# A change to a kernel

A Trainium2 kernel in raw Bass. Each change is traced through the code before it is run; then its result is given, and at the end why.

## The inputs

From the reference program:

~~~python
D_MODEL = 1024
BATCH = 1
SEQ = 256
DEPTH = 1
CHUNK = 64
EPS = 1e-6
D_MIX = D_MODEL
D_A = D_MIX // 2
A_HEADS = 4
A_HEAD_DIM = D_A // A_HEADS
GMLP_BLOCK = 128
D_B = D_MIX - D_A
B_HEADS = 4
B_KEY_DIM = D_B // B_HEADS
B_VAL_DIM = D_B // B_HEADS
D_BK = B_HEADS * B_KEY_DIM
D_BV = B_HEADS * B_VAL_DIM
D_IN = 2 * D_A + 2 * D_BK + 2 * D_BV
N_GROUPS = 4
EXPERTS_PER_GROUP = 8
N_EXPERTS = N_GROUPS * EXPERTS_PER_GROUP
TOP_K_IN_GROUP = 2
D_EXPERT = D_MODEL // 2
MOE_BLOCK = 256
GRID_W = 64
HEAD_DIM = 64
NA_HEADS = 8
NA_WIN_H = 8
NA_WIN_W = 16
GQA_HEADS = 8
GQA_KV_HEADS = 2
Q_BLOCK = 128
ROPE_THETA = 10000.0
PEER_HEADS = 8
PEER_NKEYS = 128
PEER_EXPERTS = PEER_NKEYS * PEER_NKEYS
PEER_QDIM = 256
PEER_HALF = PEER_QDIM // 2
PEER_TOPK = 16
PEER_CHUNK = 128
NA_WIDTH = NA_HEADS * HEAD_DIM
GQA_Q_WIDTH = GQA_HEADS * HEAD_DIM
GQA_KV_WIDTH = GQA_KV_HEADS * HEAD_DIM
IN_WIDTH = sum(IN_SPLITS)
IN_SPLIT_POINTS = tuple(int(p) for p in np.cumsum(IN_SPLITS)[:-1])
def setup_inputs(seed=0):
    out = dict(first_inputs(seed))
    for name, value in second_inputs(seed + 1).items():
        if name != "x":
            out[name + "_2"] = value
    return out
def setup_inputs(seed=0):
    import zlib
    import numpy as np
    out = dict(_drawn_inputs(seed))
    spreads = {}
    factors = {'hgrn_lower_bounds': 3.159,
     'b_group_router': 8.0,
     'b_expert_router': 2.845,
     'gqa_q_norm_g_2': 3.775,
     'gqa_k_norm_g_2': 3.196}
    for name, (base, spread) in spreads.items():
        noise = np.random.default_rng([zlib.crc32(name.encode()), seed]).standard_normal(out[name].shape)
        drawn = base * np.exp(spread * noise) if base else spread * noise
        out[name] = jnp.asarray(drawn.astype(out[name].dtype))
    for name, factor in factors.items():
        out[name] = (out[name] * factor).astype(out[name].dtype)
    return out
~~~

## The kernel

This version passes the check below. Parts that the changes do not touch are left out, as marked.

~~~python
from contextlib import ExitStack
import numpy as np
import concourse.bass as bass
from concourse import mybir
F32 = mybir.dt.float32
F32R = mybir.dt.float32r
U32 = mybir.dt.uint32
I32 = mybir.dt.int32
ALU = mybir.AluOpType
ACT = mybir.ActivationFunctionType
AX_X = mybir.AxisListType.X
P = 128
T = 256
NT = T // P
D = 1024
KD = D // P
# ... lines 17 to 22 left out
N_EXPERTS = 32
PER_GROUP = N_EXPERTS // N_GROUPS
D_EXPERT = 512
SLOTS = 2 * T
BLOCK = 64
BLOCKS_MAX = T // BLOCK
SLOTS_PAD = SLOTS + T
NA_HEADS = 8
DH = 64
GRID_W = 64
KROWS = T // GRID_W
WIN_W = 16
RPB_H, RPB_W = 15, 31
RPB_ROWS = 2 * KROWS - 1
GQA_HEADS = 8
KV_HEADS = 2
N_QK = GQA_HEADS + KV_HEADS
SCALE = DH ** -0.5
PEER_HEADS = 8
NKEYS = 128
TOPK = 16
HP = 2 * PEER_HEADS
RING = 6
CHUNK_COLS = 4096
IN1_ORDER = (3, 2, 5, 4, 1, 0)
CH_OUT1 = 6
CH_MOE = CH_OUT1 + 2
CH_IN2 = CH_MOE + 3 * N_EXPERTS
IN2_COLS = [(1536, 512), (2048, 256), (0, 512), (512, 512), (1024, 512),
            (2304, 512), (2816, 512), (3328, 512), (3840, 512)]
CH_PROJ = CH_IN2 + len(IN2_COLS)
# ... lines 54 to 62 stand in the diff
WIDTH = {CH_IN2 + i: cols for i, (_, cols) in enumerate(IN2_COLS)}
SPLIT_IN2 = 6
SPLIT_PROJ = SPLIT_IN2 + len(IN2_COLS)
SPLIT_OUT2 = SPLIT_PROJ + 2
HK = PEER_HEADS * TOPK
UNITS = NT * PEER_HEADS
PICKS = UNITS * TOPK
TILE_PICKS = PICKS // NT
ROWS_HELD = 11
DIAGS = 4
ROUTED_AHEAD = 2
QUERIES = ([(0, (0,)), (1, (0, 1)), (0, (1,))] + [(a, (0, 1)) for a in range(2, PEER_HEADS)])
QUERIED_AHEAD = 4
PAIR = [(0, 0), (0, 1), (0, 2), (1, 0), (1, 1), (1, 2)]
PAIRS = N_EXPERTS // 2
CONST_PARTS = [("ident", P), ("iota", SLOTS), ("window", GRID_W), ("cos", NT * DH), ("sin", NT * DH),
               ("causal", P), ("scanmask", T), ("before", P), ("ones", P), ("group", N_EXPERTS), ("first_key", N_EXPERTS), ("pair_key", N_EXPERTS // 2)]
PARAM_PARTS = [("gain1", KD), ("vgain", HEADS), ("lb0", HEADS), ("lb1", HEADS), ("ogain", HEADS),
               ("gain2", KD), ("gain12", KD), ("gain22", KD), ("gainf", KD)]
ROW_PARTS = [("qgain", DH), ("kgain", DH), ("b_s", HEADS * P), ("b_router", N_GROUPS + N_EXPERTS)]
def columns(parts):
    at, out = 0, {}
    for name, n in parts:
        out[name] = (at, at + n)
        at += n
    return out, at
CONST_AT, CONST_N = columns(CONST_PARTS)
PARAM_AT, PARAM_N = columns(PARAM_PARTS)
ROW_AT, ROW_N = columns(ROW_PARTS)
def constants():
    c = np.zeros((P, CONST_N), np.float32)
# ... lines 94 to 96 left out
    p = np.arange(P)
    put("ident", np.eye(P))
    put("causal", (p[:, None] <= p[None, :]) & (p[:, None] // CHUNK == p[None, :] // CHUNK))
    put("scanmask", np.broadcast_to(np.arange(T) % CHUNK != 0, (P, T)))
    put("iota", np.broadcast_to(np.arange(SLOTS), (P, SLOTS)))
# ... lines 102 to 104 left out
    start = np.clip(col - WIN_W // 2, 0, GRID_W - WIN_W)
    key = np.arange(GRID_W)
    inside = (key[None, :] >= start[:, None]) & (key[None, :] < start[:, None] + WIN_W)
    put("window", np.where(inside, 0.0, BIG))
    sec, nf = DH // 2, DH // 4
    t = np.arange(T)
    inv = np.float32(10000.0) ** (-np.arange(nf, dtype=np.float32) / np.float32(nf))
    ang_r = (t // GRID_W).astype(np.float32)[:, None] * inv[None, :]
    ang_c = (t % GRID_W).astype(np.float32)[:, None] * inv[None, :]
    cos = np.concatenate([np.cos(ang_r), np.cos(ang_r), np.cos(ang_c), np.cos(ang_c)], 1)
    sin = np.concatenate([-np.sin(ang_r), np.sin(ang_r), -np.sin(ang_c), np.sin(ang_c)], 1)
    put("cos", cos.reshape(NT, P, DH).transpose(1, 0, 2).reshape(P, NT * DH))
    put("sin", sin.reshape(NT, P, DH).transpose(1, 0, 2).reshape(P, NT * DH))
    put("group", np.broadcast_to(np.arange(N_EXPERTS) // PER_GROUP, (P, N_EXPERTS)))
    put("first_key", np.broadcast_to(np.arange(N_EXPERTS) * BLOCK, (P, N_EXPERTS)))
    put("pair_key", np.arange(N_EXPERTS // 2)[None, :] * 2 * BLOCK + p[:, None])
    return c
def build(nc, dram, out):
    with ExitStack() as ctx:
# ... lines 124 to 131 left out
        ARENA = 229344 - 176 * 1024
        ACTS = ARENA + RING * 16384
        def at(name, shape, offset, dt=F32):
            return nc.alloc_sbuf_tensor_at(name, shape, dt, offset=offset)
        def acts(name, shape, kib, dt=F32):
            return at(name, shape, ACTS + int(kib * 1024), dt)
        H_AT = place[0]
        h = keep("h", [P, NT, D])
        NT_AT = place[0]
        nT = keep("nT", [P, KD, T])
        param = keep("param", [P, PARAM_N])
        rows_qk = keep("rows_qk", [P, ROW_AT["b_s"][0]])
        stat_ss = keep("stat_ss", [P, NT])
        stat_ms = keep("stat_ms", [P, NT])
        stat_sd = keep("stat_sd", [P, NT])
        stat_warm = keep("stat_warm", [P, NT])
        stat_rs = keep("stat_rs", [P, NT])
        stat_ss2 = keep("stat_ss2", [P, NT])
        stat_rs1 = keep("stat_rs1", [P, NT])
        raw_scale = keep("raw_scale", [P, NT])
        gain_both = keep("gain_both", [P, KD])
        const = keep("const", [P, CONST_N])
        DEAD_AT = place[0] - 4 * (CONST_N - CONST_AT["causal"][0])
        rows = keep("rows", [P, ROW_N - ROW_AT["b_s"][0]])
        w_router = keep("w_router", [P, KD, N_GROUPS + N_EXPERTS])
        def c(name):
            a, b = CONST_AT[name]
            return const[:, a:b]
        def pr(name, i):
            a = PARAM_AT[name][0]
            return param[:, a + i:a + i + 1]
        def prs(name):
            a, b = PARAM_AT[name]
            return param[:, a:b]
        def row(name):
            a, b = ROW_AT[name]
            first = ROW_AT["b_s"][0]
# ... lines 169 to 174 stand in the diff
        def ring_rest8(s):
            return ring_rest[s][:, :].rearrange("p (k f) -> p k f", k=8)
        def ring4(s):
            return ring[s][:, :].rearrange("p (k f) -> p k f", k=4)
        half_lead1 = [at(f"half_lead1{b}", [P, CHUNK_COLS // 2], ARENA + 16384 * IN1_SLOTS + 8192 * b, F32R) for b in range(2)]
        half_lead2 = [at(f"half_lead2{b}", [P, CHUNK_COLS // 2], ARENA + 16384 * LEAD_SLOT + 8192 * b, F32R) for b in range(2)]
        nT_hi1 = at("nT_hi1", [P, KD, T], ARENA + 16384 * (IN1_SLOTS + 1), F32R)
        nT_hi = at("nT_hi", [P, KD, T], DEAD_AT, F32R)
        nT_lo = at("nT_lo", [P, KD, T], NT_AT, F32R)
        raw_hi = acts("raw_hi", [P, KD, T], 44, F32R)
        raw_lo = acts("raw_lo", [P, KD, T], 8, F32R)
        xhat = acts("xhat", [P, NT, D], 0)
        x_turn = acts("x_turn", [P, NT, D], 68)
        squares4 = acts("squares4", [P, 2 * NT, D], 20)
        mixT = acts("mixT", [P, 8, T], 0)
        hF = acts("hF", [P, HEADS, T], 8)
        hK = acts("hK", [P, HEADS, T], 12)
        hB = acts("hB", [P, HEADS, T], 16)
        hD1 = acts("hD1", [P, HEADS, T], 20)
        hD2 = acts("hD2", [P, HEADS, T], 24)
        hEB = acts("hEB", [P, HEADS, T], 28)
        hQ = acts("hQ", [P, HEADS, T], 32)
        hQE = acts("hQE", [P, HEADS, T], 36)
        hQO = acts("hQO", [P, HEADS, T], 40)
        hI = acts("hI", [P, NT, 512], 44)
        hKL = acts("hKL", [P, NT, HEADS, P], 48)
        hSC = acts("hSC", [P, NT, HEADS, P], 52)
        hS = acts("hS", [P, N_CHUNKS - 1, HEADS, P], 56)
        hG = acts("hG", [P, HEADS, T], 62)
        mU = acts("mU", [P, HEADS, T], 66)
# ... lines 205 to 221 left out
        xs = acts("xs", [P, KD, SLOTS_PAD], 20)
        x_blk = [acts(f"x_blk{j}", [P, KD, BLOCK], 4 + 2 * j) for j in range(2)]
        hid = [acts(f"hid{j}", [P, D_EXPERT], 44 + 2 * j) for j in range(2)]
        hT = [acts(f"hT{j}", [P, 4, BLOCK], 48 + j) for j in range(2)]
# ... lines 226 to 231 left out
        y_many = acts("y_many", [BLOCK, D], 12)
# ... lines 233 to 265 left out
        y_sorted = nc.dram_tensor("y_sorted", (SLOTS_PAD, D), F32, kind="Internal").ap()
        QK = N_QK * DH
        sga = acts("sga", [P, KD, T], 0)
# ... lines 269 to 277 left out
        sg_hi = acts("sg_hi", [P, KD, T], 52, F32R)
        sg_lo = acts("sg_lo", [P, KD, T], 60, F32R)
# ... lines 280 to 282 left out
        sgb = acts("sgb", [P, KD, T], 44)
# ... lines 284 to 288 left out
        rpb_wide = nc.dram_tensor("rpb_wide", (GRID_W, NA_HEADS, RPB_ROWS, GRID_W), F32, kind="Internal").ap()
# ... lines 290 to 316 left out
        row_of = at("row_of", [P, PICKS], DEAD_AT, U32)
        gates = at("gates", [P, PICKS], DEAD_AT + 1024)
        dots = at("dots", [P, PICKS], DEAD_AT + 2048)
        gelus = at("gelus", [P, PICKS], DEAD_AT + 3072)
        hidden = at("hidden", [P, PICKS], DEAD_AT + 4096)
        diags = [at(f"diags{b}", [P, P], DEAD_AT + 5120 + 512 * b) for b in range(DIAGS)]
        OUT2_LAST = BLOCK2_SLOTS[(CH_OUT2 + 1 - CH_IN2) % len(BLOCK2_SLOTS)]
        WQ_FIRST = BLOCK2_SLOTS[(CH_WQ - CH_IN2) % len(BLOCK2_SLOTS)]
        ROWS_AT = ([ACTS + 8192 * b for b in range(5)] + [ARENA + 16384 * OUT2_LAST + 8192 * b for b in range(2)]
                   + [ARENA + 16384 * LEAD_SLOT + 8192 * b for b in range(2)] + [ARENA + 16384 * WQ_FIRST + 8192 * b for b in range(2)])
        held = [at(f"held{b}", [P, 2 * D], ROWS_AT[b]) for b in range(ROWS_HELD)]
        gain_f = at("gain_f", [P, D], NT_AT)
        assert DEAD_AT + 4 * KD * T <= qk_ss_at
        assert place[0] <= ARENA
# ... lines 331 to 338 left out
        ring_full = [sem(f"ring_full{s}") for s in range(RING)]
# ... lines 340 to 402 left out
        w_used = sem("w_used")
# ... lines 404 to 455 left out
        keys_in = sem("keys_in")
        query_done = sem("query_done")
        gain22_in = sem("gain22_in")
        q_ready = sem("q_ready")
        score_done = sem("score_done")
        score_ready = sem("score_ready")
        gained = sem("gained")
        row_turned = sem("row_turned")
        scale_ready = sem("scale_ready")
        x_row_ready = sem("x_row_ready")
        row_of_ready = sem("row_of_ready")
        best_ready = sem("best_ready")
        best_exp = sem("best_exp")
        gates_ready = sem("gates_ready")
        row_full = [sem(f"row_full{b}") for b in range(ROWS_HELD)]
        dot_done = sem("dot_done")
        diag_ready = sem("diag_ready")
        row_used = sem("row_used")
        final_in = sem("final_in")
        out_ready = sem("out_ready")
        def chain(eng, s):
            n = [0]
            def link(ins):
                n[0] += 1
                ins.then_inc(s, 1)
                eng.wait_ge(s, n[0])
            return link
        def slot_of(n):
            if n < CH_MOE:
                return n % IN1_SLOTS
# ... lines 486 to 493 stand in the diff
            if n < CH_OUT1:
                return proj_done, 2 * (n + 1)
            if n < CH_MOE:
                return out1_done, 2 * (n - CH_OUT1 + 1)
            if n < CH_IN2:
                pair, i = divmod(n - CH_MOE, RING)
                j, kind = PAIR[i]
                if kind == 2:
                    return down_done, 2 * (2 * pair + j + 1)
                return w_used, 2 * (2 * pair + j) + kind + 1
            if n < CH_PROJ:
                i = n - CH_IN2
                return (p2_done, (2, 3, 5, 7, 9)[i]) if i < 5 else (gate2_done, 2 * (i - 4))
            if n < CH_OUT2:
                return branch_done, 6 + 2 * (n - CH_PROJ)
            if n < CH_WQ:
                return out2_done, 2 * (n - CH_OUT2 + 1)
            return query_done, 4 * (n - CH_WQ + 1) + 2
        def quad(t):
            return t[:, :].rearrange("p (m n) -> p m n", m=4)
        def spread(ap, shape):
            return ap.broadcast_to(shape)
        H_COUNT = [0, 4, 8, 10, 14, 18]
        H_COUNT_0 = [0, 4, 7, 9, 14, 17]
        OTHER_TABLES = (2, 4, 5)
        def act_stats(act, n):
            if n in OTHER_TABLES:
                act.wait_ge(stat_root, n)
                act.activation(stat_warm[:, :], stat_sd[:, :], ACT.Sqrt)
            if n == 0:
# ... lines 524 to 582 left out
        def half_in(tiles, i, half):
            chunk, part = HALVES[i][half]
            return half_view(tiles[slot_of(chunk)], chunk, part)
        def half_lead(i, half):
            return half_view((half_lead1 if i < SPLIT_IN2 else half_lead2)[half], HALVES[i][half][0], 0)
        def act_half(act, i, half):
# ... lines 589 to 593 left out
            act.activation(half_lead(i, half), half_in(ring, i, half), ACT.Copy).then_inc(half_hi, 1)
        def pool_half(pool, i, half):
            pool.wait_ge(half_hi, 2 * i + half + 1)
            pool.tensor_tensor(half_in(ring_rest, i, half), half_in(ring, i, half),
                               half_lead(i, half).bitcast(F32), ALU.subtract).then_inc(half_rest, 1)
        def dve_half(dve, i, half):
            dve.wait_ge(half_hi, 2 * i + half + 1)
            dve.tensor_tensor(half_in(ring_rest, i, half), half_in(ring, i, half),
# ... lines 602 to 627 left out
        def pe_columns(pe, dst, s, m):
            for k in range(KD):
                last = pe.matmul(dst, ring8(s)[:, k, m * P:(m + 1) * P], nT[:, k, :],
                                 start=(k == 0), stop=(k == KD - 1))
            return last
        def pe_rows(pe, dst, s, t, width=512):
            w = ring[s][:, 0:KD * width].rearrange("p (k f) -> p k f", k=KD)
            for k in range(KD):
                last = pe.matmul(dst, nT[:, k, t * P:(t + 1) * P], w[:, k, :],
                                 start=(k == 0), stop=(k == KD - 1))
            return last
        def pair_fill(pair, i):
            return 16 * pair + landed(CH_MOE + i)
        W_SLOT = MOE_SLOTS
# ... lines 642 to 650 left out
        BRANCH_BANK = [(0, 1, 2, 3), (5, 6, 7, 4)]
        OUT2_BANK = [0, 1, 5, 6]
        block = ctx.enter_context(nc.Block())
        @block.sync
        def _(sp):
            def load(n, src, cols=CHUNK_COLS):
                if n >= IN1_SLOTS:
                    sp.wait_ge(*chunk_read(former(n)))
                sp.dma_start(ring[slot_of(n)][:, 0:cols], src).then_inc(ring_full[slot_of(n)], 16)
            sp.dma_start(h[:, :, :], dram["x"].rearrange("(t p) d -> p t d", p=P)).then_inc(x_in, 16)
            w_in = dram["w_in"]
            sp.dma_start(const[:, 0:P], dram["const"][:, 0:P]).then_inc(const_in, 16)
            sp.dma_start(param[:, :], dram["param"]).then_inc(const_in, 16)
            for n in range(2):
                load(n, w_in[IN1_ORDER[n]])
            sp.dma_start(const[:, P:], dram["const"][:, P:]).then_inc(rows_in, 16)
            first = ROW_AT["b_s"][0]
            sp.dma_start(rows_qk[:, :], dram["rows"][:, 0:first].broadcast_to([P, first])).then_inc(rows_in, 16)
            sp.dma_start(rows[:, :], dram["rows"][:, first:].broadcast_to([P, ROW_N - first])).then_inc(rows_in, 16)
            sp.dma_start(w_sT[:, :, :], dram["w_sT"].rearrange("j (g i) -> j g i", g=HEADS)).then_inc(ws_in, 16)
            sp.dma_start(w_router[:, :, 0:N_GROUPS],
                         dram["w_group_router"].rearrange("(k p) f -> p k f", p=P)).then_inc(rows_in, 16)
            sp.dma_start(w_router[:, :, N_GROUPS:],
                         dram["w_expert_router"].rearrange("(k p) f -> p k f", p=P)).then_inc(rows_in, 16)
            for n in range(2, 6):
                load(n, w_in[IN1_ORDER[n]])
            for n in range(2):
                load(CH_OUT1 + n, dram["w_out"][n])
            rpb = dram["rpb"]
            for i in range(RPB_ROWS):
# ... lines 681 to 709 stand in the diff
                first, width = IN2_COLS[i]
                load(CH_IN2 + i, dram["w_in_2"][:, KD * first:KD * (first + width)], KD * width)
            load_in2(0)
            sp.wait_ge(w_used, 2 * N_EXPERTS)
            sp.wait_ge(rpb_spread, 16 * RPB_ROWS)
            load_in2(1)
            for r in range(KROWS):
                t, lo = r // 2, (r % 2) * GRID_W
                first = KROWS - 1 - r
                sp.dma_start(rel_bias[lo:lo + GRID_W, t, :, :],
                             rpb_wide[:, :, first:first + KROWS, :].rearrange("c a k d -> c a (k d)")).then_inc(bias_in, 16)
            for i in range(2, len(IN2_COLS)):
                load_in2(i)
            for i, name in enumerate(("w_proj_a", "w_proj_b")):
                load(CH_PROJ + i, dram[name])
            for i in range(2):
                load(CH_OUT2 + i, dram["w_out_2"][i])
            for i in range(3):
                load(CH_WQ + i, dram["w_q"][i])
            sp.wait_ge(merged_ready, 4)
            sp.dma_start(keysT[:, :, :], dram["keysT"].rearrange("c (a n) -> c a n", n=NKEYS)).then_inc(keys_in, 16)
            sp.dma_start(gain22_row[:, :], dram["gain22_row"].broadcast_to([P, D])).then_inc(gain22_in, 16)
            load(CH_WQ + 3, dram["w_q"][3])
            sp.wait_ge(query_done, 2 * len(QUERIES))
            sp.dma_start(gain_f[:, :], dram["norm_f_g"].broadcast_to([P, D])).then_inc(final_in, 16)
            for t in range(NT):
                sp.wait_ge(out_ready, t + 1)
                sp.dma_start(out[t * P:(t + 1) * P, :], h[:, t, :]).then_inc(stored, 16)
            sp.wait_ge(stored, 16 * NT)
        @block.gpsimd
        def _(pool):
# ... lines 741 to 757 left out
            with pool.If(load_most > BLOCK):
                pool.wait_ge(xs_act, 4)
                pool.wait_ge(xs_dve, 4)
                def many_copies(e, peeled):
                    first = pool.value_load(starts_i[0:1, bass.ds(e, 1)], min_val=0, max_val=SLOTS)
                    for b in range(BLOCKS_MAX):
                        if b or not peeled:
                            pool.wait_ge(many_up, e * BLOCKS_MAX + b)
                        pool.tensor_copy(x_blk[0][:, :, :], xs[:, :, bass.ds(first + b * BLOCK, BLOCK)]).then_inc(x_ready, 1)
# ... lines 767 to 769 left out
            with pool.Else():
                def expert_input(e, j, peeled):
                    first = pool.value_load(starts_i[0:1, bass.ds(e, 1)], min_val=0, max_val=SLOTS)
                    if not peeled:
                        pool.wait_ge(w_used, 2 * e - 2)
# ... lines 775 to 777 left out
                    pool.tensor_copy(x_blk[j][:, :, :], xs[:, :, bass.ds(first, BLOCK)]).then_inc(x_ready, 1)
# ... lines 779 to 785 left out
            for i in range(PICKS):
# ... lines 787 to 791 left out
                elif b >= 9:
                    pool.wait_ge(*chunk_read(CH_WQ))
                pool.indirect_dma_start(held[b][:, :], None, dram["uv"],
                                        bass.IndirectOffsetOnAxis(ap=row_of[:, i:i + 1], axis=0)).then_inc(row_full[b], 16)
        @block.scalar
        def _(act):
# ... lines 798 to 890 left out
            with act.If(load_most > BLOCK):
                def many_scalar(e, peeled):
                    first = act.value_load(starts_i[0:1, bass.ds(e, 1)], min_val=0, max_val=SLOTS)
                    for b in range(BLOCKS_MAX):
                        n = e * BLOCKS_MAX + b
                        act.wait_ge(many_gate, n + 1)
                        act.activation(hid[0][0:BLOCK, :], bank[0][0:BLOCK, :], ACT.Silu).then_inc(sil_ready, 1)
                        act.wait_ge(hid_turned, n + 1)
                        act.activation(hT[0][:, :, :].rearrange("p f s -> p (f s)"), bank[4][:, 0:4 * BLOCK],
# ... lines 900 to 903 left out
                        act.activation(y_many[:, 0:512], bank[6][0:BLOCK, :], ACT.Copy).then_inc(y_act, 1)
                        act.wait_ge(y_act, n + 1)
                        act.wait_ge(y_dve, n + 1)
                        act.dma_start(y_sorted[bass.ds(first + b * BLOCK, BLOCK)], y_many[:, :]).then_inc(many_stored, 16)
# ... lines 908 to 919 left out
            with act.Else():
                def silu(e, j):
                    act.wait_ge(w_used, 2 * e + 2)
                    act.activation(hid[j][BLOCK:P, :], bank[j][0:BLOCK, :], ACT.Silu).then_inc(sil_ready, 1)
                def turned(e, j):
                    act.wait_ge(hid_turned, e + 1)
                    act.activation(hT[j][:, :, :].rearrange("p f s -> p (f s)"), bank[2][:, 0:4 * BLOCK],
                                   ACT.Copy).then_inc(hT_ready, 1)
                def copy_out(e, j, each=False):
                    act.wait_ge(down_done, 2 * e + 2)
                    for half in range(2):
                        last = act.activation(y_pair[j * BLOCK:(j + 1) * BLOCK, half * 512:(half + 1) * 512],
                                              bank[3][half * BLOCK:(half + 1) * BLOCK, :], ACT.Copy)
# ... lines 933 to 1120 left out
        def _(pe):
# ... lines 1122 to 1193 left out
            def out1(half, t, mixer):
                n = CH_OUT1 + half
                for k in range(HEADS * mixer, HEADS * mixer + HEADS):
                    last = pe.matmul(bank[OUT1_BANK[2 * half + t]][:, :], mixT[:, k, t * P:(t + 1) * P],
                                     ring8(slot_of(n))[:, k, :], start=(k == 0), stop=(k == 2 * HEADS - 1))
# ... lines 1199 to 1221 left out
            def router(part):
                pe.wait_ge(nT_act, ROUTER_TURN + part + 1)
                pe.wait_ge(nT_dve, ROUTER_TURN + part + 1)
                for t in range(NT):
                    for k in range(4 * part, 4 * part + 4):
                        last = pe.matmul(bank[6][:, t * 64:t * 64 + NE], nT[:, k, t * P:(t + 1) * P], w_router[:, k, :],
                                         start=(k == 0 and t == 0), stop=(k == KD - 1 and t == NT - 1))
                return last
            pe.wait_ge(rows_in, 80)
            turn_tile(0, 1, 1, ROUTER_ROW_BANK).then_inc(row_turned, 1)
            router(0)
            router(1).then_inc(router_done, 1)
            pe.wait_ge(assign_ready, 1)
            both = assigned[:, :, :].rearrange("p t e -> p (t e)")
            pe.matmul(bank[5][:, 0:64], c("before"), both, start=True, stop=True)
            pe.matmul(bank[5][:, 64:128], c("ones"), both, start=True, stop=True).then_inc(rank_done, 1)
            def gather(part):
                pe.wait_ge(pick_ready, NT * (part + 1))
                for rows_of in (xhat_lead, xhat_rest):
                    pe.wait_ge(*((xhat_lead_ready, NT) if rows_of is xhat_lead else (xhat_rest_ready, NT)))
                    for k in range(KD):
                        dst = bank[GATHER_BANK[part][k // 2]][:, (k % 2) * T:(k % 2 + 1) * T]
                        for t in range(NT):
                            last = pe.matmul(dst, rows_of[:, t, k * P:(k + 1) * P], pick_slot[:, t, part * T:(part + 1) * T],
                                             start=(rows_of is xhat_lead and t == 0 and k % 2 == 0),
                                             stop=(rows_of is xhat_rest and t == NT - 1 and k % 2 == 1))
                        if k % 2 and rows_of is xhat_rest:
                            last.then_inc(gather_done, 1)
            gather(0)
            pe.wait_ge(starts_ready, 1)
            load_most = pe.value_load(most_i[0:1, 0:1], min_val=0, max_val=T)
            pe.wait_ge(diag_built, 1)
            for i in range(4):
                for t in range(NT):
                    o = (i % 2) * T + t * P
                    last = pe.matmul(bank[4 + i // 2][:, o:o + P], c("ones"), diag[:, i, t, :], start=True, stop=True)
                if i % 2:
# ... lines 1259 to 1265 stand in the diff
                pe.matmul(dst[:, 0:BLOCK], hidden[part, 0:P], ident[part, part], start=True, stop=True)
                for f in range(1, 4):
                    last = pe.transpose(dst[:, f * BLOCK:(f + 1) * BLOCK], hidden[part, f * P:(f + 1) * P], ident[part, part])
                return last
            def expert_out(half, w, hidden_t):
                for f in range(4):
                    last = pe.matmul(bank[6 + half][0:BLOCK, :], hidden_t[:, f, :],
                                     ring4(w)[:, f, half * 512:(half + 1) * 512], start=(f == 0), stop=(f == 3))
                return last
            def expert_out_both(dst, w, hidden_t):
                for f in range(4):
                    for half in range(2):
                        last = pe.matmul(dst[half * BLOCK:(half + 1) * BLOCK, :], hidden_t[:, f, :],
                                         ring4(w)[:, f, half * 512:(half + 1) * 512], start=(f == 0), stop=(f == 3))
                return last
            with pe.If(load_most > BLOCK):
# ... lines 1282 to 1288 stand in the diff
                            pe.wait_ge(x_ready, n + 1)
                            expert_in(bank[0], w_g, x_blk[0]).then_inc(many_gate, 1)
                            expert_in(bank[2], w_u, x_blk[0]).then_inc(many_up, 1)
                            pe.wait_ge(hid_ready, n + 1)
                            expert_turn(bank[4], hid[0], slice(0, BLOCK)).then_inc(hid_turned, 1)
                            pe.wait_ge(hT_ready, n + 1)
                            if b or j or not peeled:
                                pe.wait_ge(y_act, n)
                                pe.wait_ge(y_dve, n)
                            for half in range(2):
                                expert_out(half, w_d, hT[0]).then_inc(many_down, 1)
                        pe.wait_ge(many_down, 2 * (2 * pair + j + 1) * BLOCKS_MAX)
                        pe.nop().then_inc(w_used, 2)
                        pe.nop().then_inc(down_done, 2)
                pe.wait_ge(rows_kept, 2)
                gather(1)
                pe.wait_ge(xs_act, 4)
                pe.wait_ge(xs_dve, 4)
                pe.wait_ge(many_picked, 2 * NT)
                for s in range(SLOTS // P):
                    for t in range(NT):
                        o = (s % 2) * T + t * P
                        last = pe.transpose(bank[4 + s // 2][:, o:o + P], pick_wt[:, t, s * P:(s + 1) * P], ident)
                    if s % 2:
                        last.then_inc(many_turned, 1)
                pe.wait_ge(many_weighted, 2)
                many_products(0, True)
                with pe.Fori(1, PAIRS) as pair:
                    many_products(pair, False)
                pe.nop().then_inc(combined, PAIRS - 1)
                pe.wait_ge(many_stored, 16 * N_EXPERTS * BLOCKS_MAX + 32)
                for b in range(2):
                    for use in range(4):
                        half, t = divmod(use, NT)
                        for s in (2 * b, 2 * b + 1):
                            last = pe.matmul(bank[4 + use][:, :], slot_wt[:, s, t * P:(t + 1) * P],
                                             y_rows[:, s, half * 512:(half + 1) * 512],
                                             start=(s == 0), stop=(s == SLOTS // P - 1))
                        if b:
                            last.then_inc(combined, 1)
            with pe.Else():
                def gate_and_up(e, pair, j, peeled):
# ... lines 1331 to 1342 stand in the diff
                        pe.wait_ge(hT_ready, e)
                    pe.wait_ge(hid_ready, e + 1)
                    expert_turn(bank[2], hid[j], slice(BLOCK, P)).then_inc(hid_turned, 1)
                def down(e, pair, j, first):
                    pe.wait_ge(ring_full[W_SLOT[3 * j + 2]], pair_fill(pair, 3 * j + 2))
                    pe.wait_ge(hT_ready, e + 1)
                    if not first:
                        pe.wait_ge(y_act, e)
                    expert_out_both(bank[3], W_SLOT[3 * j + 2], hT[j]).then_inc(down_done, 2)
                def combine(pair, first, last):
                    pe.wait_ge(share_ready, 2 * pair + 2)
                    pe.wait_ge(y_act, 2 * pair + 2)
                    for use in range(4):
                        if last and use == 2:
                            pe.wait_ge(y_act, N_EXPERTS + 1)
                        half, t = divmod(use, NT)
                        ins = pe.matmul(bank[4 + use][:, :], share[:, 0, t * P:(t + 1) * P], y_pair[:, half * 512:(half + 1) * 512],
                                        start=first, stop=last)
                        if last:
                            ins.then_inc(combined, 1)
                    if not last:
                        ins.then_inc(combined, 1)
                gate_and_up(0, 0, 0, True)
                turn(0, 0, True)
                gate_and_up(1, 0, 1, True)
                pe.wait_ge(rows_kept, 2)
                gather(1)
                down(0, 0, 0, True)
                turn(1, 1, False)
                for j in range(2):
                    gate_and_up(2 + j, 1, j, False)
                    down(1 + j, j, 1 - j, False)
# ... lines 1375 to 1379 left out
                with pe.Fori(2, PAIRS) as pair:
                    for j in range(2):
                        e = 2 * pair + j
                        gate_and_up(e, pair, j, False)
                        down(e - 1, pair - 1 + j, 1 - j, False)
# ... lines 1385 to 1387 left out
                down(N_EXPERTS - 1, PAIRS - 1, 1, False)
# ... lines 1389 to 1532 left out
            def query_part(j, e, ks):
                a, tiles = QUERIES[j]
                w = ring8(slot_of(CH_WQ + a // 2))
                m = 2 * (a % 2) + e
                tok = token_span(tiles)
                for k in ks:
                    last = pe.matmul(bank[QUERY_BANK[e]][:, tok], w[:, k, m * P:(m + 1) * P], nT[:, k, tok],
                                     start=(k == 0), stop=(k == KD - 1))
                return last
            def query(j):
                ring_wait(pe, CH_WQ + QUERIES[j][0] // 2)
                pe.wait_ge(q_ready, 2 * j)
                for e in range(2):
                    query_part(j, e, range(KD)).then_inc(query_done, 1)
# ... lines 1547 to 1565 left out
            for e in range(2):
                query_part(0, e, range(4, KD)).then_inc(query_done, 1)
# ... lines 1568 to 1589 left out
        def _(dve):
# ... lines 1591 to 1594 left out
            dve.tensor_copy(half_lead(0, 0), half_in(ring, 0, 0)).then_inc(half_hi, 1)
# ... lines 1596 to 1662 left out
            for g in range(HEADS):
                dve.wait_ge(mixed_done, g // 2 + 1)
                src = bank[7 if g < 2 else 4][:, (g % 2) * T:(g % 2 + 1) * T].rearrange("p (t i) -> p t i", t=NT)
                bias = spread(row("b_s")[:, g * P:(g + 1) * P].unsqueeze(1), [P, NT, P])
                dst = mixT[:, g, :].rearrange("p (t i) -> p t i", t=NT)
                link(dve.scalar_tensor_tensor(dst, src, pr("vgain", g), bias, ALU.mult, ALU.add))
# ... lines 1669 to 1779 left out
            for i in range(4):
                src = (slot_key, wt)[i // 2]
                for t in range(NT):
                    last = dve.tensor_scalar(diag[:, i, t, :], ident, src[:, i % 2, t:t + 1], None, ALU.mult)
# ... lines 1784 to 1795 left out
            with dve.If(load_most > BLOCK):
                gathered(1)
                dve.wait_ge(rows_kept, 2)
                def many_vector(e, peeled):
                    for b in range(BLOCKS_MAX):
# ... lines 1801 to 1803 left out
                        dve.tensor_tensor(hid[0][0:BLOCK, :], bank[2][0:BLOCK, :], hid[0][0:BLOCK, :], ALU.mult).then_inc(hid_ready, 1)
# ... lines 1805 to 1807 left out
                        dve.tensor_copy(y_many[:, 512:], bank[7][0:BLOCK, :]).then_inc(y_dve, 1)
# ... lines 1809 to 1818 left out
            with dve.Else():
                def product(e, j):
                    dve.wait_ge(w_used, 2 * e + 2)
                    dve.wait_ge(sil_ready, e + 1)
                    dve.tensor_tensor(hid[j][BLOCK:P, :], bank[j][BLOCK:P, :], hid[j][BLOCK:P, :], ALU.mult).then_inc(hid_ready, 1)
                def share_of(pair, first):
                    if not first:
                        dve.wait_ge(combined, pair)
                    dve.scalar_tensor_tensor(share[:, :, :].rearrange("p k t -> p (k t)"),
                                             key_rows[:, :, :].rearrange("p k t -> p (k t)"), c("pair_key")[:, bass.ds(pair, 1)],
# ... lines 1829 to 1845 left out
            dve.wait_ge(w_used, 2 * N_EXPERTS)
# ... lines 1847 to 1913 left out
            for t in range(NT):
                for i, (a, b) in enumerate(((0, GQA_HEADS), (GQA_HEADS, N_QK))):
                    src = qk[:, t, a * DH:b * DH].rearrange("p (a s e f) -> p (a s) e f", s=2, e=2, f=DH // 4)
                    dst = qk_rot[:, t, a * DH:b * DH].rearrange("p (a s e f) -> p (a s) e f", s=2, e=2, f=DH // 4)
                    for half in range(2):
                        table = spread(halves(sin_gain[:, i, t, :], half).unsqueeze(1), [P, b - a, 2, DH // 4])
                        last = dve.tensor_tensor(dst[:, :, half, :].rearrange("p (a s) f -> p a s f", s=2),
                                                 src[:, :, 1 - half, :].rearrange("p (a s) f -> p a s f", s=2), table, ALU.mult)
# ... lines 1922 to 2120 left out
                    if k == 7 and unit + ROUTED_AHEAD < UNITS:
                        route(unit + ROUTED_AHEAD)
                    if unit == PEER_HEADS and k == 6:
                        final_sum(0)
                    if unit == PEER_HEADS and k == 12:
                        final_out(0)
            final_sum(1)
            final_out(1)
        return locals()
def layouts(inputs):
    g = {k: np.asarray(v) for k, v in inputs.items()}
    def by_partition(w):
        n, rows, cols = w.shape
        return w.reshape(n, rows // P, P, cols).transpose(0, 2, 1, 3).reshape(n, P, -1)
    def by_chunk(w):
        return by_partition(w.reshape(D, -1, 512).transpose(1, 0, 2))
    def by_half(w):
        return np.concatenate([by_partition(w[:, :, c:c + 512])[0] for c in (0, 512)], axis=1)
    def across(a):
        return a.reshape(-1, P).T
    out = {
        "x": g["x"][0],
        "const": constants(),
        "param": np.concatenate([
            across(g["norm1_gain"][0]), across(g["gmlp_v_gain"][0]), across(g["hgrn_lower_bounds"][0]),
            across(g["hgrn_lower_bounds"][1]), across(g["hgrn_out_gain"][0]), across(g["norm2_gain"][0]),
            across(g["norm1_g_2"][0]), across(g["norm2_g_2"][0]), across(g["final_gain"])], axis=1),
        "rows": np.concatenate([g["gqa_q_norm_g_2"][0], g["gqa_k_norm_g_2"][0], g["gmlp_b_s"][0].reshape(-1),
                                g["b_group_router"][0], g["b_expert_router"][0]])[None],
        "w_in": by_chunk(g["w_in"][0]),
        "w_sT": g["gmlp_w_s"][0].transpose(2, 0, 1).reshape(P, HEADS * P),
# ... lines 2152 to 2159 stand in the diff
        "rpb": g["na_rpb_2"][0].reshape(-1),
        "w_proj_a": by_half(g["w_proj_a_2"]),
        "w_proj_b": by_half(g["w_proj_b_2"]),
        "w_out_2": by_chunk(g["w_out_2"][0]),
        "w_q": by_chunk(g["peer_w_q_2"][0]),
        "keysT": g["peer_sub_keys_2"][0].transpose(3, 0, 1, 2).reshape(P, HP * NKEYS),
        "uv": np.concatenate([g["peer_u_2"][0], g["peer_v_2"][0]], axis=1),
        "gain22_row": g["norm2_g_2"],
        "norm_f_g": g["norm_f_g_2"][None],
    }
    return {k: np.ascontiguousarray(v) for k, v in out.items()}
def kernel(**inputs):
    import concourse.bacc as bacc
    from concourse.bass_utils import run_bass_kernel_spmd
    arrays = layouts(inputs)
    nc = bacc.Bacc("TRN2", target_bir_lowering=False, num_devices=1)
    dram = {k: nc.dram_tensor(f"in_{k}", v.shape, mybir.dt.from_np(v.dtype), kind="ExternalInput").ap()
            for k, v in arrays.items()}
    out = nc.dram_tensor("out", (T, D), F32, kind="ExternalOutput").ap()
    build(nc, dram, out)
    r = run_bass_kernel_spmd(nc, [{f"in_{k}": v for k, v in arrays.items()}], core_ids=[0])
    return r.results[0]["out"].reshape(1, T, D)
~~~

## The check

Each version is built for the chip and then run in the instruction-level simulator with its race detector on. The run must end, and the outputs must be finite and agree with the reference within bounds. A version can fail by a data race, a semaphore race, a deadlock, NaN or inf, wrong values, a read of memory that it has not written, or a refusal by the build. The simulator fills memory that was never written with NaN and refuses most reads of bytes that still belong to an earlier tile. The race detector takes semaphore waits and drains, with what follows from them, as order. Queue order serves between TensorE's matmuls and transposes, except in the row-tile case below; on another engine it does not order a compute instruction's write after an earlier compute instruction's read, whatever the distance. It also counts as data races, when nothing orders them, two engines on one PSUM bank and 32-partition quadrant, reads included; two matmuls from different row tiles of one tiling mode into one bank and quadrant; and two Pool instructions in which different Q7 cores both read or both write the same 16 partitions, the cores being counted from each operand's start partition. A wait on an engine's compute instruction covers its earlier compute instructions. Most reads of SBUF or PSUM bytes last written under another tensor's name are refused, padding included.

## Change 1, to the kernel above

~~~diff
--- before.py
+++ after.py
@@ -54,9 +54,9 @@
 CH_OUT2 = CH_PROJ + 2
 CH_WQ = CH_OUT2 + 2
 CH_END = CH_WQ + 4
-MOE_SLOTS = (0, 1, 4, 5, 2, 3)
+MOE_SLOTS = (0, 1, 4, 2, 3, 5)
 LEAD_SLOT = 1
-BLOCK2_SLOTS = (0, 5, 2, 4, 3)
+BLOCK2_SLOTS = (0, 2, 3, 4, 5)
 IN1_SLOTS = 4
 HALVES = ([((n, 0), (n, 1)) for n in range(6)] + [((CH_IN2 + i, 0), (CH_IN2 + i, 1)) for i in range(len(IN2_COLS))]
           + [((CH_PROJ, c), (CH_PROJ + 1, c)) for c in range(2)] + [((CH_OUT2, k), (CH_OUT2 + 1, k)) for k in range(2)])
@@ -169,6 +169,11 @@
             return rows_qk[:, a:b] if b <= first else rows[:, a - first:b - first]
         ident = c("ident")
         ring = [at(f"ring{s}", [P, CHUNK_COLS], ARENA + 16384 * s) for s in range(RING)]
+        ring_pair = {s: at(f"ring_pair{s}", [P, 2 * CHUNK_COLS], ARENA + 16384 * s) for s in (MOE_SLOTS[0], MOE_SLOTS[3])}
+        def gate_up8(s):
+            if s in ring_pair:
+                return ring_pair[s][:, 0:CHUNK_COLS].rearrange("p (k f) -> p k f", k=8)
+            return ring_pair[s - 1][:, CHUNK_COLS:].rearrange("p (k f) -> p k f", k=8)
         def ring8(s):
             return ring[s][:, :].rearrange("p (k f) -> p k f", k=8)
         ring_rest = [at(f"ring_rest{s}", [P, CHUNK_COLS], ARENA + 16384 * s, F32R) for s in range(RING)]
@@ -486,8 +491,10 @@
             return MOE_SLOTS[(n - CH_MOE) % RING] if n < CH_IN2 else BLOCK2_SLOTS[(n - CH_IN2) % len(BLOCK2_SLOTS)]
         def former(n):
             return max([i for i in range(n) if slot_of(i) == slot_of(n)], default=CH_OUT1 - 1)
+        def with_gate(n):
+            return CH_MOE <= n < CH_IN2 and PAIR[(n - CH_MOE) % RING][1] == 1
         def landed(n):
-            return 16 * sum(slot_of(i) == slot_of(n) for i in range(n + 1))
+            return 16 * sum(slot_of(i) == slot_of(n) and not with_gate(i) for i in range(n + 1))
         def ring_wait(eng, n):
             eng.wait_ge(ring_full[slot_of(n)], landed(n))
         def chunk_read(n):
@@ -681,29 +688,35 @@
                 first = (RPB_H // 2 - (KROWS - 1) + i) * RPB_W + RPB_W // 2
                 src = bass.AP(rpb.tensor, first, [[RPB_H * RPB_W, NA_HEADS], [-1, GRID_W], [1, GRID_W]])
                 sp.dma_start(rpb_wide[:, :, i, :].rearrange("c a d -> a c d"), src).then_inc(rpb_spread, 16)
-            def expert_source(i, pair):
-                j, kind = PAIR[i]
-                w = dram[("w_gate", "w_up", "w_down")[kind]]
-                return w[bass.ds(2 * pair + j, 1)].rearrange("e p f -> p (e f)")
-            for i in (0, 1, 3, 2, 4, 5):
-                load(CH_MOE + i, expert_source(i, 0))
+            def gate_and_up(i, pair):
+                src = dram["w_gate_up"][bass.ds(2 * pair + PAIR[i][0], 1)].rearrange("e p f -> p (e f)")
+                sp.dma_start(ring_pair[W_SLOT[i]][:, :], src).then_inc(ring_full[W_SLOT[i]], 16)
+            def down(i, pair):
+                src = dram["w_down"][bass.ds(2 * pair + PAIR[i][0], 1)].rearrange("e p f -> p (e f)")
+                sp.dma_start(ring[W_SLOT[i]][:, :], src).then_inc(ring_full[W_SLOT[i]], 16)
+            for i in (0, 2, 5, 3):
+                sp.wait_ge(*chunk_read(former(CH_MOE + i)))
+                if i == 0 or i == 3:
+                    sp.wait_ge(*chunk_read(former(CH_MOE + i + 1)))
+                    gate_and_up(i, 0)
+                else:
+                    down(i, 0)
             sp.wait_ge(h_ready, 4)
             sp.dma_start(gain_row[:, :], dram["final_gain"].broadcast_to([P, D])).then_inc(gain_in, 16)
             def reload(i, pair):
                 j, kind = PAIR[i]
                 if kind == 2:
                     sp.wait_ge(down_done, 4 * pair + 2 * j - 2)
+                    down(i, pair)
                 else:
-                    sp.wait_ge(w_used, 4 * pair + 2 * j + kind - 3)
-                sp.dma_start(ring[W_SLOT[i]][:, :], expert_source(i, pair)).then_inc(ring_full[W_SLOT[i]], 16)
-            for i in (0, 1, 3, 4, 2):
+                    sp.wait_ge(w_used, 4 * pair + 2 * j - 2)
+                    gate_and_up(i, pair)
+            for i in (0, 3, 2):
                 reload(i, 1)
             with sp.Fori(2, PAIRS) as pair:
                 reload(0, pair)
-                reload(1, pair)
                 reload(5, pair - 1)
                 reload(3, pair)
-                reload(4, pair)
                 reload(2, pair)
             reload(5, PAIRS - 1)
             def load_in2(i):
@@ -1259,7 +1272,7 @@
                     last.then_inc(rows_spread, 1)
             def expert_in(dst, w, block_in):
                 for k in range(KD):
-                    last = pe.matmul(dst[0:BLOCK, :], block_in[:, k, :], ring8(w)[:, k, :],
+                    last = pe.matmul(dst[0:BLOCK, :], block_in[:, k, :], gate_up8(w)[:, k, :],
                                      start=(k == 0), stop=(k == KD - 1))
                 return last
             def expert_turn(dst, hidden, part):
@@ -1282,7 +1295,7 @@
                 def many_products(pair, peeled):
                     for j in range(2):
                         w_g, w_u, w_d = W_SLOT[3 * j:3 * j + 3]
-                        for kind in range(3):
+                        for kind in (0, 2):
                             pe.wait_ge(ring_full[W_SLOT[3 * j + kind]], pair_fill(pair, 3 * j + kind))
                         for b in range(BLOCKS_MAX):
                             n = (2 * pair + j) * BLOCKS_MAX + b
@@ -1331,12 +1344,11 @@
                     if not peeled:
                         pe.wait_ge(hid_ready, e - 1)
                     pe.wait_ge(x_ready, e + 1)
-                    for kind in range(2):
-                        pe.wait_ge(ring_full[W_SLOT[3 * j + kind]], pair_fill(pair, 3 * j + kind))
+                    pe.wait_ge(ring_full[W_SLOT[3 * j]], pair_fill(pair, 3 * j))
                     for k in range(KD):
                         for kind in range(2):
                             last = pe.matmul(bank[j][kind * BLOCK:(kind + 1) * BLOCK, :], x_blk[j][:, k, :],
-                                             ring8(W_SLOT[3 * j + kind])[:, k, :], start=(k == 0), stop=(k == KD - 1))
+                                             gate_up8(W_SLOT[3 * j + kind])[:, k, :], start=(k == 0), stop=(k == KD - 1))
                     last.then_inc(w_used, 2)
                 def turn(e, j, first):
                     if not first:
@@ -2152,8 +2164,7 @@
         "w_out": by_chunk(g["w_out"][0]),
         "w_group_router": g["w_group_router"][0],
         "w_expert_router": g["w_expert_router"][0],
-        "w_gate": by_partition(g["w_gate"][0]),
-        "w_up": by_partition(g["w_up"][0]),
+        "w_gate_up": np.concatenate([by_partition(g["w_gate"][0]), by_partition(g["w_up"][0])], axis=2),
         "w_down": by_partition(g["w_down"][0]),
         "final_gain": g["final_gain"][None],
         "w_in_2": np.concatenate([by_partition(g["w_in_2"][:, :, a:a + n])[0] for a, n in sorted(IN2_COLS)], axis=1),
~~~

### Trace

1. The hunks, in order.
 - MOE_SLOTS goes from (0,1,4,5,2,3) to (0,1,4,2,3,5). BLOCK2_SLOTS goes from (0,5,2,4,3) to (0,2,3,4,5).
 - `ring_pair` holds two 32 KiB aliases, over slots 0-1 and 2-3. `gate_up8` is a view into them.
 - `with_gate` is new, and `landed` no longer counts up-projection chunks.
 - SP: one DMA fetches gate and up together. First-load order, `reload` waits and loop bodies change.
 - `expert_in` reads through `gate_up8`.
 - `many_products` waits on kinds 0 and 2 only.
 - PE `gate_and_up` waits on the gate slot only and reads through `gate_up8`.
 - `layouts`: `w_gate_up` replaces `w_gate` and `w_up`.

2. Slots. The PAIR order gives gate0→0, up0→1, down0→4, gate1→2, up1→3, down1→5. `(MOE_SLOTS[0], MOE_SLOTS[3])` is (0, 2). Each alias is 2*4096*4 = 32768 bytes, at ARENA+0 and ARENA+32768, which ends at slot 4. `gate_up8(1)` takes `ring_pair[0][:, 4096:]` and `gate_up8(3)` takes `ring_pair[2][:, 4096:]`. No KeyError can arise, since callers pass only W_SLOT of kinds 0 and 1, that is 0, 1, 2, 3. No new space is taken.

3. Source shape. `by_partition` of [32,1024,512] gives (32,128,4096), and joining on axis 2 gives (32,128,8192). A slice of one expert rearranged "e p f -> p (e f)" is [128,8192], equal to the destination. Gate fills columns 0-4095 and up the rest, in (k f) order, matching the view. Each run is 32 KiB; 128 partitions spread over 16 engines, far below the Trainium skill's limit of 65,535 descriptors per engine on its DMA page.

4. First loads: are the old bytes free?
 - i=0: slot 0's former is chunk 4, so proj_done ≥ 10. The extra wait for slot 1 is chunk 5, proj_done ≥ 12. Both halves are covered.
 - i=2: slot 4 has no former, and the default 5 gives proj_done ≥ 12. `half_lead1` lies there and its last use is the sixth projection.
 - i=5: slot 5, again proj_done ≥ 12. `nT_hi1` lies there. Slot 5 was formerly gate1's, under this same wait.
 - i=3: slot 2's former is chunk 6, out1_done ≥ 2; slot 3's is chunk 7, out1_done ≥ 4. Both are waited for by `chunk_read(former(CH_MOE + i + 1))`.
 The earlier projections' readers of `half_lead1` among ACT, Pool and DVE precede the matmuls through lines left out.

5. Fill counts. ring_full[0] gets chunks 0 and 4, then gate0 of pair 0: 48, and `landed(CH_MOE)` counts 3, giving 48. ring_full[2] gets chunks 2 and 6, then gate1: 48 on both sides. Slots 4 and 5 give 16 each. For pair 7, slot 0 is 48 + 112 = 160, and the real increments are 2 + 8 = 10 DMAs, 160. For pair 15 it is 288 on both sides. Loads per slot: slot 0 has first + `reload(0,1)` + 14 trips = 16. Slot 5 has first + `reload(5, pair-1)` for pairs 1 to 14 + the tail = 16.

6. Counts after the experts. Does anything still expect increments on slots 1 and 3? Slot 3 next holds CH_IN2+2: `landed` is chunks 3 and 7, ups excluded, plus one = 48. The real sum is 32 + 16 = 48. Slot 1 is not in BLOCK2_SLOTS. Slot 2 for CH_IN2+1 is 2+16+1 = 19 fills, 304, both ways.

7. Reload waits. PE raises w_used by 2 after the last of 16 matmuls, which covers both kinds. Pair 1: `reload(0,1)` needs 4-2 = 2, after expert 0. `reload(3,1)` needs 4, after expert 1. Pair 15: 58 after expert 28, and 60 after expert 29. In each case both halves of the alias have been read. The down waits are unchanged: pair 1 slot 4 needs down_done 2, slot 5 needs 4. In the many branch, w_used rises from a nop, a sequencer instruction, but `pe.wait_ge(many_down, ...)` comes just before it, so all the expert's matmuls are complete.

8. Could the new SP order hang? Pair 0 is loaded in full before `h_ready`. PE does gate_and_up(0) and (1), releasing `reload(0,1)` and `reload(3,1)`; down(0) releases `reload(2,1)`. On trip pair=2, `reload(0,2)` needs w_used 6 from expert 2, whose weights are loaded. `reload(5,1)` needs down_done 4 from down(1), which uses slot 5's pair 0. `reload(3,2)` needs 8 from expert 3, loaded. `reload(2,2)` needs down_done 6 from down(2), slot 4 pair 1, loaded. The pattern repeats. On the last trip `reload(5,14)` and `reload(2,15)` are followed by `reload(5,15)` at down_done 60, reached by down(29). No cycle closes.

9. Can a gate wait pass before the up half lands? There is one DMA with one full increment of 16 for both halves. The skill's DMA page says only the full 16 means all data landed, and that two DMAs in flight on one semaphore break this. The next fill is issued only after w_used, hence after PE's wait, so two never overlap.

10. Second block's formers. IN2+0 in slot 0: gate0 of pair 15, w_used ≥ 61, met by 62. IN2+1 in slot 2: gate1, 63, plus the explicit 64. IN2+2 in slot 3: up1, 64. IN2+3 in slot 4: down_done 62. IN2+4 in slot 5: down_done 64. The kinds in this order match the old ones. IN2+5 and later use indices modulo 5, a pure relabelling.

11. `half_lead2` in LEAD_SLOT 1 now lies over bytes last filled by `ring_pair[0]`. DVE has `dve.wait_ge(w_used, 2 * N_EXPERTS)` first, covering expert 30's reads. ACT's wait is left out, but the slot's holder, up0, is the same as before.

12. Gather slots: OUT2_LAST is index 12%5 = 2, slot 3; WQ_FIRST is index 3, slot 4. WQ chunks take indices 3,4,0,1, slots 4,5,0,2, so slot 3 is free for held5 and held6. This follows from the tuple, not from fixed numbers. The wait for them is on a line left out.

13. Names. Slots 0-3 are written as `ring_pair` and read so by PE in both branches. Down weights are written and read as `ring`. Does the second block read stale `ring_pair` bytes? IN2+1 writes only 2048 columns of slot 2, which formerly held a gate written as `ring`. The printed `pe_rows` bounds its view by KD*width. `half_view`'s body is left out; WIDTH exists to bound it.

14. Weighing. The riskiest new access is the 32 KiB DMA over slots 2-3 in the first load, closed by the added `chunk_read(former(CH_MOE + i + 1))` wait. Counts, lifetimes, names and the SP/PE order all agree in the printed lines. What remains is unseen code tied to a fixed slot or name. The version is expected to pass.

Verdict before the run: it passes the check (chance of passing: 88 in 100).

### Result

The version passed the check. It also gave the right result on a Trainium2 chip.

## Why change 1 passed

A near version read memory that it had not written, or went out of bounds:

~~~text
RuntimeError: Attempt to read data for sbuf tensor ring0_65 (id: 22) accessed memory that's potentially conflicting with
  - ring_pair0_71 (line 135, 
~~~

From that version to this one:

~~~diff
--- before.py
+++ after.py
@@ -171,4 +171,8 @@
         ring = [at(f"ring{s}", [P, CHUNK_COLS], ARENA + 16384 * s) for s in range(RING)]
         ring_pair = {s: at(f"ring_pair{s}", [P, 2 * CHUNK_COLS], ARENA + 16384 * s) for s in (MOE_SLOTS[0], MOE_SLOTS[3])}
+        def gate_up8(s):
+            if s in ring_pair:
+                return ring_pair[s][:, 0:CHUNK_COLS].rearrange("p (k f) -> p k f", k=8)
+            return ring_pair[s - 1][:, CHUNK_COLS:].rearrange("p (k f) -> p k f", k=8)
         def ring8(s):
             return ring[s][:, :].rearrange("p (k f) -> p k f", k=8)
@@ -1269,5 +1273,5 @@
             def expert_in(dst, w, block_in):
                 for k in range(KD):
-                    last = pe.matmul(dst[0:BLOCK, :], block_in[:, k, :], ring8(w)[:, k, :],
+                    last = pe.matmul(dst[0:BLOCK, :], block_in[:, k, :], gate_up8(w)[:, k, :],
                                      start=(k == 0), stop=(k == KD - 1))
                 return last
@@ -1345,5 +1349,5 @@
                         for kind in range(2):
                             last = pe.matmul(bank[j][kind * BLOCK:(kind + 1) * BLOCK, :], x_blk[j][:, k, :],
-                                             ring8(W_SLOT[3 * j + kind])[:, k, :], start=(k == 0), stop=(k == KD - 1))
+                                             gate_up8(W_SLOT[3 * j + kind])[:, k, :], start=(k == 0), stop=(k == KD - 1))
                     last.then_inc(w_used, 2)
                 def turn(e, j, first):
~~~

The easiest place to break is the name under which the weights are read. SP now fills slots 0 to 3 in pairs, through `sp.dma_start(ring_pair[W_SLOT[i]][:, :], src)`. The check refuses most reads of SBUF or PSUM bytes last written under another tensor's name, even at the right address. That rule comes from the check and the message, not from a hardware page.

The near version kept `ring8(...)` in `expert_in` and in PE's `gate_and_up`, so PE asked for `ring0` while `ring_pair0` had written those bytes. The message names exactly that pair. Which of the two readers met it is not stated. This version reads both through `gate_up8`: the gate in `ring_pair[s][:, 0:CHUNK_COLS]`, the up half in `ring_pair[s - 1][:, CHUNK_COLS:]`. The offsets fit: slot 1 is `ring_pair[0]` from byte 16384, slot 3 is `ring_pair[2]` from byte 16384. Down weights stay under `ring`.

The other risks are closed too. The first pair load over slots 2 and 3 waits for chunks 6 and 7 (`out1_done` 2 and 4). `reload` waits for `4 * pair + 2 * j - 2`, reached after the last matmul of both kinds. `not with_gate(i)` in `landed` keeps slot 3's later count at 48, which is what its three DMAs give.

Whether the near version's bytes would be right on a chip is not run; by the addresses they likely would be.

The trace in hindsight. The forecast was right. Step 13 reached the deciding point, that slots 0 to 3 are written and read as `ring_pair`, with steps 2 and 3 giving the layout; the trace ranked the first load over slots 2 and 3 as riskier.

Step 13 is false in "slot 2, which formerly held a gate written as `ring`". Under the old `MOE_SLOTS` slot 2 held the odd expert's up weights (index 4), and the gate was in slot 5 (index 3).

The fill counts 48, 160, 288 and 304 and the waits 58, 60, 61 and 63 recount correctly.

Steps 4, 11, 12 and 13 leaned on left-out lines (the `half_lead1` readers, ACT's wait, the wait before `held5`, the body of `half_view`). The pass settles these for the simulator's run.

To carry over. When one DMA through a wider alias replaces several through narrower tensors, check that every reader of those bytes uses the alias's name and offset, and that fill counts drop the removed DMAs.
